# A change to a kernel

A Trainium2 kernel in raw Bass. Each change is traced through the code before it is run; then its result is given, and at the end why.

## The inputs

From the reference program:

~~~python
D_MODEL = 1024
BATCH = 1
SEQ = 1024
DEPTH = 2
MLA_HEADS = 4
MLA_Q_LORA = 256
MLA_KV_LORA = 128
MLA_NOPE = 64
MLA_ROPE = 32
MLA_V = 64
ROPE_THETA = 10000.0
LRU_WIDTH = 256
LRU_BLOCKS = 4
LRU_BLOCK_W = LRU_WIDTH // LRU_BLOCKS
CONV_WIDTH = 4
LRU_C = 8.0
SB_HEADS = 4
SB_HD = 64
HG_HEADS = 4
HG_DK = 64
HG_DV = 64
HG_CHUNK = 64
Q_BLOCK = 128
GROUP_W = MLA_HEADS * MLA_V
D_MIX = MLA_HEADS * MLA_V + LRU_WIDTH + SB_HEADS * SB_HD + HG_HEADS * HG_DV
FFN_HIDDEN = -(-8 * D_MODEL // (3 * 256)) * 256
NORM_EPS = 1e-6
MASK_VALUE = -1e30
LB_FLOOR = 1e-30
IN_WIDTHS = (MLA_Q_LORA, MLA_KV_LORA, MLA_ROPE,
             LRU_WIDTH, LRU_WIDTH,
             SB_HEADS * SB_HD, SB_HEADS * SB_HD, SB_HEADS * SB_HD,
             HG_HEADS * HG_DK, HG_HEADS * HG_DK, HG_HEADS * HG_DV, HG_HEADS * HG_DV)
D_IN = sum(IN_WIDTHS)
kernel_name = 'hybrid_parallel_mla_rglru_stickbreak_hgrn2'
~~~

The reference program's inputs, by name, type and shape:

~~~text
x: float32 [1, 1024, 1024]
positions: int32 [1, 1024]
ln1_g: float32 [2, 1024]
w_in: float32 [2, 1024, 2720]
mla_q_norm_g: float32 [2, 256]
mla_w_uq: float32 [2, 256, 384]
mla_kv_norm_g: float32 [2, 128]
mla_w_ukv: float32 [2, 128, 512]
lru_conv_w: float32 [2, 4, 256]
lru_conv_b: float32 [2, 256]
lru_w_a: float32 [2, 4, 64, 64]
lru_b_a: float32 [2, 256]
lru_w_x: float32 [2, 4, 64, 64]
lru_b_x: float32 [2, 256]
lru_lambda: float32 [2, 256]
hgrn_lb_logits: float32 [2, 256]
hgrn_norm_g: float32 [2, 256]
group_norm_g: float32 [2, 3, 256]
w_out: float32 [2, 1024, 1024]
ln2_g: float32 [2, 1024]
w_ffn_gate: float32 [2, 1024, 2816]
w_ffn_up: float32 [2, 1024, 2816]
w_ffn_down: float32 [2, 2816, 1024]
final_norm_g: float32 [1024]
~~~

## The kernel

This version passes the check below. Parts that the changes do not touch are left out, as marked.

~~~python
import math
import numpy as np
import concourse.bass as bass
from concourse import mybir
from contextlib import ExitStack
F32 = mybir.dt.float32
F32R = mybir.dt.float32r
I32 = mybir.dt.int32
U8 = mybir.dt.uint8
BF16 = mybir.dt.bfloat16
ACT = mybir.ActivationFunctionType
ALU = mybir.AluOpType
AX = mybir.AxisListType
P = 128
D = 1024
S = 1024
DEPTH = 2
KT = D // P
TT = S // P
HALF = 512
PAIRS = 2
Q_LORA, KV_LORA, NOPE, ROPE, HD = 256, 128, 64, 32, 64
# ... lines 23 to 35 left out
MLA_SCALE = (NOPE + ROPE) ** -0.5
SB_SCALE = HD ** -0.5
# ... lines 38 to 49 left out
def build(nc, x, positions, vec_table, w_in, w_uq, w_ukv, w_a, w_x, lb_logits, lam, w_out,
# ... lines 51 to 53 left out
    with ctx:
        base = (nc.sbuf_base + 31) // 32 * 32
        cursor = [base]
        def fixed(name, shape, dtype=F32):
            size = math.prod(shape[1:]) * (1 if dtype == U8 else 2 if dtype == BF16 else 4)
            t = nc.alloc_sbuf_tensor_at(name, shape, dtype, offset=cursor[0])
# ... lines 60 to 83 left out
        R0 = cursor[0]
        KB = 1024
        def at_u(name, kb, shape, dtype=F32):
            return nc.alloc_sbuf_tensor_at(name, shape, dtype, offset=U0 + kb * KB)
        def at_r(name, kb, shape, dtype=F32):
            return nc.alloc_sbuf_tensor_at(name, shape, dtype, offset=R0 + kb * KB)
# ... lines 90 to 94 left out
        ps = ctx.enter_context(nc.psum_tensor("ps", [P, 8, HALF], F32))
        def pair(p, rows=slice(0, P)):
            return ps[rows, 2 * p:2 * p + 2, :]
# ... lines 98 to 102 left out
        def sem(name):
            s = ctx.enter_context(nc.semaphore(name))
            names.append(s)
            return s
        def sems(name, n):
            return [sem(f"{name}{i}") for i in range(n)]
        def end_of_block():
            nc.all_engine_barrier(sems_to_clear=range(names[0].num, names[-1].num + 1))
        raw_loaded = sems("raw_loaded", 2)
# ... lines 112 to 114 left out
        bank_free = sems("pair_free", 4)
# ... lines 116 to 143 left out
        def product(pe, bank0, lhs, rhs, kt, before_k=None, order=None):
            order = list(range(kt)) if order is None else order
            for k in order:
                if before_k is not None:
# ... lines 148 to 150 left out
                for n, (a, b) in enumerate(((lh, rh), (lh, rl), (ll, rh))):
                    for half in range(2):
                        last = nc.tensor.matmul(ps[:, bank0 + half, :], a, b[:, half * HALF:(half + 1) * HALF],
# ... lines 154 to 161 left out
        def project_slot(pe, n, job, p, before_k=None, order=None, ahead=2):
# ... lines 163 to 165 left out
            if job is not None:
                last.then_inc(proj_done, 1)
        def norm_sems(name):
            return tuple(sem(f"{name}_{part}") for part in ("sq", "acc", "hi", "lo"))
        def norm_act(act, F, m, SQ, hi, gain):
# ... lines 171 to 174 left out
            if hi is not None:
                nc.scalar.activation(hi, h[:, m, :], ACT.Copy, scale=gain).then_inc(hi_done, 1)
# ... lines 177 to 190 left out
        def norm_pe(pe, F, ACC, p, done):
            pe.wait_ge(F[1], KT - 1)
            for half in range(2):
                last = nc.tensor.matmul(ps[:, 2 * p + half, :], ones[:, :], ACC[:, half * HALF:(half + 1) * HALF],
                                        start=True, stop=True)
            last.then_inc(done, 1)
        def norm_rs(act, p, read):
            nc.scalar.activation(wide(RS[:, :]), pair(p), ACT.Ln, scale=1.0 / D,
                                 bias=eps[:, 0:1]).then_inc(read[0], 1)
            act.wait_ge(*read)
            nc.scalar.activation(RS[:, :], RS[:, :], ACT.Exp, scale=-0.5).then_inc(rstd_ready, 1)
# ... lines 202 to 206 left out
        def load_bd_slots(sp, row0):
            for n, c in enumerate((C_HF, C_HQ)):
                src = w_in[row0:row0 + D, c:c + P].rearrange("(k p) c -> p k c", p=P)
                sp.dma_start(raw[n][:, :].rearrange("p (k c) -> p k c", c=P), src).then_inc(raw_loaded[n], 16)
        XIN = [at_u(f"x_in{i}", 32 + 4 * i, [P, D]) for i in range(TT)]
        XSQ = [at_u(f"x_sq{i}", 4 * i, [P, D]) for i in range(2)]
# ... lines 213 to 221 left out
        x_loaded = sems("x_loaded", TT)
# ... lines 223 to 234 left out
        with nc.Block() as block:
# ... lines 236 to 263 left out
            def _(dve):
# ... lines 265 to 269 left out
                for to, at in ((ident_b, K_ID), (neg_strict, K_NEGS), (neg_causal, K_NEGC)):
                    nc.vector.tensor_copy(to[:, :], CO[:, at:at + P]).then_inc(dve_step, 1)
# ... lines 272 to 314 left out
                for part in (TWO_PI_1, TWO_PI_2, TWO_PI_3):
                    turn(nc.vector.scalar_tensor_tensor(AN[:, :], RK[:, :], -part, AN[:, :], ALU.mult, ALU.add))
# ... lines 317 to 347 left out
            def _(act):
# ... lines 349 to 351 left out
                nc.scalar.activation(LV[:, 1, :], LV[:, 1, :], ACT.Exp, scale=-1.0).then_inc(lam_soft, 1)
# ... lines 353 to 368 left out
                nc.scalar.activation(XMS[:, :], XMS[:, :], ACT.Ln, scale=1.0 / D, bias=eps[:, 0:1]).then_inc(x_rs, 1)
                act.wait_ge(x_rs, 1)
                nc.scalar.activation(XMS[:, :], XMS[:, :], ACT.Exp, scale=-0.5).then_inc(x_rs, 1)
                act.wait_ge(h_written, TT)
                for m in range(KT):
                    nc.scalar.activation(uhi[:, m, :], h[:, m, :], ACT.Copy, scale=ln1(m)).then_inc(norm0[2], 1)
# ... lines 375 to 379 left out
                nc.scalar.activation(RT[0:32, :], RK[0:32, :], ACT.Sin, scale=-1.0,
# ... lines 381 to 383 left out
            def _(pe):
# ... lines 385 to 387 left out
                for half in range(2):
                    last = nc.tensor.matmul(ps[0:64, 4 + half, :], ones[0:1, 0:64],
                                            PF[0:1, half * HALF:(half + 1) * HALF], start=True, stop=True)
                last.then_inc(pos_done, 1)
                for t in range(TT):
# ... lines 393 to 395 left out
                    for k in range(KT):
                        b = 2 * (t % 2) + k // 4
                        last = nc.tensor.transpose(ps[:, b, (k % 4) * P:(k % 4 + 1) * P],
                                                   XIN[t][:, k * P:(k + 1) * P], ident)
                    last.then_inc(proj_done, 1)
                def before(k):
                    pe.wait_ge(norm0[3], k + 1)
                    if k == 4:
                        pe.wait_ge(rs_diag, 1)
                        for half in range(2):
                            last = nc.tensor.matmul(ps[:, 6 + half, :], ones[:, :],
# ... lines 407 to 416 left out
        bF, bT, bB, bM, bK, bCUM, bQ, bG, bV = (
            at_r(n, 16 + 4 * i, [P, S]) for i, n in enumerate(
# ... lines 419 to 421 left out
        SC = at_r("scores", 60, [P, NCH, 2, P])
# ... lines 423 to 487 left out
        def group_bd(l, pr):
            following = (C_HF + P, C_HQ + P, C_X + P) if pr == 0 else (C_CQ, C_CQ + P, C_CKV)
            slots = {3: C_GATE + pr * P, 4: C_HG + pr * P, 5: C_HI + pr * P}
            slots.update({6 + i: c for i, c in enumerate(following)})
# ... lines 492 to 497 left out
            with nc.Block() as block:
                @block.sync
                def _(sp):
# ... lines 501 to 505 left out
                    for W, src in ((WA, w_a), (WX, w_x)):
                        for j in range(2):
                            at = slice(64 * j, 64 * j + 64)
                            row = (l * 4 + pr * 2 + j) * 64
                            sp.dma_start(W[at, at], src[row:row + 64, :]).then_inc(gate_loaded, 16)
# ... lines 511 to 518 left out
                def _(pe):
                    def level(L, chunk):
# ... lines 521 to 524 left out
                        for j in range(2):
                            rows = slice(64 * j, 64 * j + 64)
                            last = nc.tensor.matmul(ps[:, 4 + 2 * (L % 2) + j, chunk * 64:(chunk + 1) * 64],
# ... lines 528 to 551 left out
                    for half in range(2):
                        last = nc.tensor.matmul(ps[:, half, :], CO[:, K_HEADS:K_HEADS + P],
# ... lines 554 to 560 left out
                    for half in range(2):
                        last = nc.tensor.matmul(ps[:, 2 + half, :], WX[:, :], XC[:, half * HALF:(half + 1) * HALF],
# ... lines 563 to 565 left out
                    for half in range(2):
                        last = nc.tensor.matmul(ps[:, half, :], WA[:, :], XC[:, half * HALF:(half + 1) * HALF],
# ... lines 568 to 572 left out
                    for c in range(NCH):
                        last = nc.tensor.transpose(ps[:, c // 4, (c % 4) * P:(c % 4 + 1) * P],
# ... lines 575 to 578 left out
                    def keys_transposed(k):
                        if k == 6:
                            pe.wait_ge(ke_ready, 1)
                            pe.wait_ge(sc_ready, 2 * (LEVELS - 1))
                            for c in range(NCH):
                                last = nc.tensor.transpose(ps[:, 6 + c // 4, (c % 4) * P:(c % 4 + 1) * P],
# ... lines 585 to 590 left out
                    for c in range(NCH):
                        last = nc.tensor.matmul(ps[:, 4 + c // 4, (c % 4) * P:(c % 4 + 1) * P],
                                                bM[:, c * P:(c + 1) * P], VTOK[:, c, :], start=True, stop=True)
                    last.then_inc(upd_done, 1)
                    def outputs(k):
                        if 1 <= k <= 4:
                            if k == 1:
                                pe.wait_ge(qe_ready, 1)
                            for c in (2 * k - 2, 2 * k - 1):
                                if c >= 1:
                                    pe.wait_ge(st_ready, 2 * c)
                                    nc.tensor.matmul(ps[:, 6 + c // 4, (c % 4) * P:(c % 4 + 1) * P], ST[:, c - 1, :],
                                                     bT[:, c * P:(c + 1) * P],
                                                     start=True, stop=False, skip_group_check=True)
                                for j in range(2):
                                    rows = slice(64 * j, 64 * j + 64)
                                    last = nc.tensor.matmul(ps[rows, 6 + c // 4, (c % 4) * P:(c % 4 + 1) * P],
# ... lines 608 to 611 left out
                        if k == 7:
                            pe.wait_ge(osq_ready, 1)
                            pe.wait_ge(st_ready, 2 * NCH)
                            for half in range(2):
                                last = nc.tensor.matmul(ps[:, 4 + half, :], CO[:, K_HEADS:K_HEADS + P],
# ... lines 617 to 620 left out
                def _(act):
# ... lines 622 to 634 left out
                    nc.scalar.activation(bT[:, :], bT[:, :], ACT.Exp, scale=-1.0).then_inc(f_soft, 1)
# ... lines 636 to 641 left out
                    nc.scalar.activation(bT[:, :], bT[:, :], ACT.Exp, scale=-1.0).then_inc(f_soft2, 1)
# ... lines 643 to 672 left out
                    nc.scalar.activation(TR[:, :], TR[:, :], ACT.Sigmoid, bias=col(V_BA)).then_inc(gates_ready, 1)
                    nc.scalar.activation(TI[:, :], TI[:, :], ACT.Sigmoid, bias=col(V_BX)).then_inc(gates_ready, 1)
                    act.wait_ge(bank_free[0], 3)
                    act.wait_ge(conv_step, 4)
                    nc.scalar.activation(XP[:, 0:S], bG[:, :], ACT.Sigmoid).then_inc(silu_th, 1)
                    act.wait_ge(gelu_in, 1)
                    nc.scalar.activation(GE[:, :], GE[:, :], ACT.Sigmoid, scale=2 * math.sqrt(2 / math.pi) * 0.044715)\
# ... lines 680 to 682 left out
                    nc.scalar.activation(TH[:, :], TR[:, :], ACT.Tanh, scale=bound(LB_C1)).then_inc(decay_ready, 1)
# ... lines 684 to 687 left out
                    nc.scalar.activation(XP[:, 0:S], TR[:, :], ACT.Exp, scale=bound(LB_C1)).then_inc(decay_ready, 1)
# ... lines 689 to 692 left out
                    nc.scalar.activation(TH[:, :], TH[:, :], ACT.Relu, scale=-1.0).then_inc(root_ready, 1)
# ... lines 694 to 701 left out
                    nc.scalar.activation(wide(bF[:, :]), pair(2), ACT.Ln, scale=1.0 / HD, bias=eps[:, 0:1])\
                        .then_inc(orstd, 1)
                    act.wait_ge(orstd, 1)
                    nc.scalar.activation(bF[:, :], bF[:, :], ACT.Exp, scale=-0.5).then_inc(orstd, 1)
                @block.vector
                def _(dve):
# ... lines 708 to 712 left out
                    def read(p, to):
                        nc.vector.tensor_tensor(wide(to), pair(p), wide(RS[:, :]), ALU.mult).then_inc(bank_free[p], 1)
# ... lines 715 to 738 left out
                    def level_scores(L):
# ... lines 740 to 746 left out
                        for j in range(2):
                            to = SC[:, :, j, :].rearrange("p c (b s n) -> p c b s n", s=2, n=n)[:, :, :, 1, :]
                            of = ps[:, 4 + 2 * (L % 2) + j, :].rearrange("p (c b n) -> p c b n", c=NCH, n=n)
                            nc.vector.copy_predicated(to, m.broadcast_to([P, NCH, 64 // n, n]), of)\
# ... lines 751 to 766 left out
                    for c in range(NCH):
                        at = slice(c * P, (c + 1) * P)
                        nc.vector.tensor_tensor_scan(bCUM[:, at], ones[:, :], bM[:, at], 0.0, ALU.mult, ALU.add)\
# ... lines 770 to 837 left out
                    for c in range(NCH):
                        if c >= 1:
                            dve.wait_ge(st_ready, 2 * c)
                        for j in range(2):
                            r = slice(64 * j, 64 * j + 64)
                            upd = ps[r, 4 + c // 4, (c % 4) * P + 64 * j:(c % 4) * P + 64 * j + 64]
# ... lines 844 to 886 left out
        KH = [at_u(f"mla_k{pr}", 32 * pr, [P, 2, S]) for pr in range(PAIRS)]
        QH = [at_u(f"mla_q{pr}", 32 * pr + 16, [P, 2, S]) for pr in range(PAIRS)]
# ... lines 889 to 899 left out
        JOB = {name: j for j, name in enumerate(LAT_JOBS)}
        LAT_SLOTS = ["cq0", "cq1", "ckv", "kr", "sbq0", "sbk0", "sbv0", "sbq1", "sbk1", "sbv1", "mla0", "mla1"]
        LAT_SLOTS += ["out0", "out1"]
        SLOT = {name: n for n, name in enumerate(LAT_SLOTS)}
        SLOT_END = {name: JOB.get(name, JOB["vv0"] if name == "mla0" else JOB["vv1"]) for name in LAT_SLOTS[:-2]}
        MLA_N, MLA_PE, MLA_K, MLA_V = 0, P, 512, 640
        def latents(l):
# ... lines 907 to 922 left out
            with nc.Block() as block:
                @block.sync
                def _(sp):
                    cols = {"cq0": C_CQ, "cq1": C_CQ + P, "ckv": C_CKV, "sbq0": C_SBQ, "sbq1": C_SBQ + P,
                            "sbk0": C_SBK, "sbk1": C_SBK + P, "sbv0": C_SBV, "sbv1": C_SBV + P}
                    for n, name in enumerate(LAT_SLOTS):
                        to = raw[n % 2][:, :].rearrange("p (k c) -> p k c", c=P)
                        def w_cols(c, width):
                            return w_in[bass.ds(l * D, D), c:c + width].rearrange("(k p) c -> p k c", p=P)
                        if n < 3:
                            continue
                        if name[:3] == "out":
                            m = int(name[-1])
                            parts = [(to, w_out[bass.ds(l * D, D), m * P:(m + 1) * P]
                                      .rearrange("(k p) c -> p k c", p=P))]
                        elif name in cols:
                            parts = [(to, w_cols(cols[name], P))]
                        elif name == "kr":
                            parts = []
                            for r in range(2):
                                parts += [(to[:, :, 64 * r:64 * r + 32], w_cols(C_ROPE, 32)),
                                          (to[:, :, 64 * r + 32:64 * r + 48], w_cols(C_ROPE + 16, 16)),
                                          (to[:, :, 64 * r + 48:64 * r + 64], w_cols(C_ROPE, 16))]
# ... lines 946 to 949 left out
                def _(pool):
                    dmas = [0, 0]
                    for n, name in enumerate(LAT_SLOTS):
                        if n < 3:
                            continue
                        dmas[n % 2] += 6 if name == "kr" else 12 if name.startswith("mla") else 1
                        jobs = SLOT_END[LAT_SLOTS[n - 2]] - 1
                        split_slot(pool, n, dmas[n % 2], jobs, 768 if name.startswith("mla") else 1024, ahead=3)
                @block.tensor
                def _(pe):
                    for j, name in enumerate(LAT_JOBS):
                        if j < 2:
                            continue
# ... lines 963 to 967 left out
                        elif name in ("sum_q", "sum_kv"):
                            q = name == "sum_q"
                            pe.wait_ge(lat_sq, 2 if q else 3)
                            for half in range(2):
                                at = slice(half * HALF, (half + 1) * HALF)
                                for k in range(2 if q else 1):
                                    last = nc.tensor.matmul(ps[:, 2 * p + half, :], ones[:, :], LSQ[k][:, at],
                                                            start=(k == 0), stop=(k == 1 or not q))
                            last.then_inc(proj_done, 1)
                        elif name[:2] == "vT":
# ... lines 978 to 980 left out
                            for c in range(TT):
                                last = nc.tensor.transpose(ps[:, 2 * p + c // 4, (c % 4) * P:(c % 4 + 1) * P],
                                                           src[:, c * P:(c + 1) * P], ident)
                            last.then_inc(proj_done, 1)
                        else:
                            kind, pr = name[:2], int(name[-1])
                            n = SLOT[f"mla{pr}"]
                            pe.wait_ge(slot_split, n - 2)
                            pe.wait_ge(lat_lo, 3)
                            off = {"qn": MLA_N, "qp": MLA_PE, "kn": MLA_K, "vv": MLA_V}[kind]
                            if kind in ("qn", "qp"):
# ... lines 992 to 997 left out
                def _(act):
                    def read(name, to):
                        j = JOB[name]
                        act.wait_ge(proj_done, j - 1)
                        return nc.scalar.activation(to, pair(j % 4), ACT.Copy)
# ... lines 1003 to 1008 left out
                    def latent_rs(name, width):
                        p, n = JOB[name] % 4, JOB[name] // 4 + 1
                        act.wait_ge(proj_done, JOB[name] - 1)
                        nc.scalar.activation(wide(LRS[:, :]), pair(p), ACT.Ln, scale=1.0 / width,
                                             bias=eps[:, 0:1]).then_inc(bank_free[p], 1)
                        act.wait_ge(bank_free[p], n)
                        nc.scalar.activation(LRS[:, :], LRS[:, :], ACT.Exp, scale=-0.5).then_inc(lat_rs, 1)
# ... lines 1016 to 1026 left out
                    for pr in range(PAIRS):
                        for name, to in ((f"qn{pr}", QH), (f"kn{pr}", KH)):
                            j = JOB[name]
                            act.wait_ge(proj_done, j - 1)
                            scale = MLA_SCALE if to is KH else 1.0
                            nc.scalar.activation(wide(to[pr][0:64, 0, :]), pair(j % 4, slice(0, 64)), ACT.Copy,
                                                 scale=scale).then_inc(lat_read, 1)
                            act.wait_ge(lat_read, 6 * pr + (1 if to is QH else 2))
                            nc.scalar.activation(wide(to[pr][0:64, 1, :]), pair(j % 4, slice(64, P)), ACT.Copy,
                                                 scale=scale).then_inc(bank_free[j % 4], 1)
                        done(f"vv{pr}", read(f"vv{pr}", wide(VF[pr][:, :])))
                        if pr == 0:
                            act.wait_ge(key_rope, 2)
                            for hd in range(4):
                                nc.scalar.activation(KH[hd // 2][64:96, hd % 2, :], RT[64:96, :], ACT.Copy,
                                                     scale=MLA_SCALE).then_inc(lat_read, 1)
# ... lines 1043 to 1047 left out
                def _(dve):
                    def read(name, to):
# ... lines 1050 to 1052 left out
                        nc.vector.tensor_tensor(wide(to), pair(j % 4), wide(RS[:, :]), ALU.mult)\
# ... lines 1054 to 1074 left out
                    for k in range(2):
                        dve.wait_ge(lat_hi, k + 1)
                        nc.vector.tensor_tensor(CQL[:, k, :], CQ[:, k, :], CQH[:, k, :].bitcast(F32),
                                                ALU.subtract).then_inc(lat_lo, 1)
                    dve.wait_ge(lat_rs, 2)
                    nc.vector.scalar_tensor_tensor(CKV[:, :], CKV[:, :], vecs[:, V_KVN:V_KVN + 1],
                                                   LRS[:, :], ALU.mult, ALU.mult).then_inc(lat_t, 1)
                    read("sbq1", SBQ[:, 1, :])
                    dve.wait_ge(lat_hi, 3)
                    nc.vector.tensor_tensor(CKL[:, :], CKV[:, :], CKH[:, :].bitcast(F32),
                                            ALU.subtract).then_inc(lat_lo, 1)
                    read("sbk1", SBK[:, 1, :])
                    read("sbv1", VF[1][:, :])
                    n = 1
                    for pr in range(PAIRS):
                        j = JOB[f"qp{pr}"]
                        dve.wait_ge(proj_done, j - 1)
                        for i in range(2):
                            if pr + i:
                                dve.wait_ge(rope_part, n)
                            else:
                                dve.wait_ge(key_rope, 2)
                            nc.vector.tensor_tensor(wide(QH[pr][64:96, i, :]), pair(j % 4, slice(32 * i, 32 * i + 32)),
                                                    wide(cos), ALU.mult).then_inc(rope_part, 1)
                            ins = nc.vector.tensor_tensor(wide(RTMP[64:96, :]),
                                                          pair(j % 4, slice(64 + 32 * i, 96 + 32 * i)), wide(sin),
                                                          ALU.mult)
                            if i == 0:
                                ins.then_inc(rope_part, 1)
                                n += 2
                                dve.wait_ge(rope_part, n)
                            else:
                                ins.then_inc(bank_free[j % 4], 1)
                                n += 1
                                dve.wait_ge(rope_part, n)
                                dve.wait_ge(bank_free[j % 4], j // 4 + 1)
                            nc.vector.tensor_tensor(QH[pr][64:96, i, :], QH[pr][64:96, i, :],
                                                    RTMP[64:96, :], ALU.add).then_inc(rope_part, 1)
                            n += 1
# ... lines 1114 to 1124 stand in the diff
        PTM = [[at_r(f"mla_prob_t0{j}", 40 + 4 * j, [P, TT, P]) for j in range(2)],
               [nc.alloc_sbuf_tensor_at(f"mla_prob_t1{j}", [P, TT, P], F32,
                                        offset=R0 + 64 * KB + 8 * (S + 8) + j * 4 * KB) for j in range(2)]]
        RINV = at_r("mla_inverse", 105, [P, 2, P])
        z_done = sem("z_done")
# ... lines 1130 to 1136 stand in the diff
        rinv_ready = sem("rinv_ready")
        rinv_copied = sem("rinv_copied")
        unit_done = sem("unit_done")
# ... lines 1140 to 1145 stand in the diff
            return MLA_TILES[i // PAIRS] + 1
        def queries(tile):
            return slice(tile * P, (tile + 1) * P)
        def head_rows(j):
            return slice(j * HD, (j + 1) * HD)
        Z_ROUNDS = [(i, a, min(a + HALF, sb_keys(i) * P)) for i in range(JOBS) for a in range(0, sb_keys(i) * P, HALF)]
        def rounds_of(i):
            return [(r, a, e) for r, (job, a, e) in enumerate(Z_ROUNDS) if job == i]
        def last_round(i):
            return rounds_of(i)[-1][0]
        UNITS = []
        for step_ in range(2 * JOBS + 4):
            for j_ in range(2):
                if 0 <= step_ - 2 < JOBS:
                    UNITS += [("sb", step_ - 2, j_, b) for b in range(0, sb_keys(step_ - 2), 4)]
            for j_ in range(2):
                if 0 <= step_ - JOBS - 1 < JOBS:
                    UNITS += [("mla", step_ - JOBS - 1, j_, b) for b in range(0, mla_keys(step_ - JOBS - 1), 4)]
        def units_of(kind, i, j):
            return [(u, unit[3]) for u, unit in enumerate(UNITS) if unit[:3] == (kind, i, j)]
        def last_unit(kind, i, j):
            return units_of(kind, i, j)[-1][0]
        def unit_bank(u):
            return 4 + u % 3
        def group_ac():
            with nc.Block() as block:
                @block.tensor
                def _(pe):
# ... lines 1174 to 1180 stand in the diff
                                                    SBK[head_rows(j), p, a:e], start=True, stop=True)
                        if last_part:
                            for j in range(2):
                                last = nc.tensor.matmul(ps[:, 2 * (r % 2) + j, e - a - P:e - a], ident_b[:, :],
                                                        neg_strict[:, :], start=False, stop=True,
                                                        skip_group_check=True)
                        last.then_inc(z_done, 1)
                    def mla_scores(i, j):
                        p, q_at, n = i % PAIRS, queries(MLA_TILES[i // PAIRS]), mla_keys(i) * P
# ... lines 1190 to 1196 stand in the diff
                                             KH[p][0:96, j, a:e], start=True, stop=True)
                        nc.tensor.matmul(ps[:, 2 * j + a // HALF, e - a - P:e - a], ident_b[:, :], neg_causal[:, :],
                                         start=False, stop=True, skip_group_check=True).then_inc(s_done, 1)
                    def transposes(kind, i, j, src, keys):
                        for u, b0 in units_of(kind, i, j):
                            if u >= 3:
                                pe.wait_ge(unit_read[u % 3], u // 3)
                            for b in range(b0, min(b0 + 4, keys)):
                                last = nc.tensor.transpose(ps[:, unit_bank(u), (b - b0) * P:(b - b0 + 1) * P],
                                                           src[:, b * P:(b + 1) * P], ident)
                            last.then_inc(unit_done, 1)
                    def values(kind, i, pt, v, keys):
                        for j in range(2):
                            u = last_unit(kind, i, j)
                            for at in range(max(0, u - 1), u + 1):
                                pe.wait_ge(unit_read[at % 3], at // 3 + 1)
                        for b in range(keys):
                            for j in range(2):
                                last = nc.tensor.matmul(ps[head_rows(j), 7, 0:P], v[:, i % PAIRS, b, head_rows(j)],
                                                        pt[j][:, b, :], start=(b == 0), stop=(b == keys - 1))
                        return last
                    for s in range(2 * JOBS + 3):
                        m = s - JOBS
                        parts = rounds_of(s) if s < JOBS else []
# ... lines 1221 to 1234 stand in the diff
                                pe.wait_ge(pv_read, i)
                            values("sb", i, PTS[i % 2], SBV, sb_keys(i)).then_inc(pv_done, 1)
                        for j in range(2):
                            if 0 <= m < JOBS:
                                mla_scores(m, j)
                            if 1 <= m <= JOBS:
                                pe.wait_ge(pm_ready, 2 * (m - 1) + j + 1)
                                transposes("mla", m - 1, j, PM[(m - 1) % 2][j], mla_keys(m - 1))
                        if 2 <= m < JOBS + 2:
                            i = m - 2
                            pe.wait_ge(pv_read, JOBS + i)
                            pe.wait_ge(rinv_ready, i + 1)
                            for j in range(2):
                                nc.tensor.matmul(ps[head_rows(j), 7, P:2 * P],
                                                 RSUM[:, i % 4, 2 + j:3 + j].broadcast_to([P, HD]), ident,
                                                 start=True, stop=True)
                            values("mla", i, PTM[i % 2], MV, mla_keys(i)).then_inc(pv_done, 1)
                @block.vector
# ... lines 1253 to 1262 stand in the diff
                            dve.wait_ge(unit_done, u + 1)
                            nc.vector.tensor_copy(pt[0][:, b0:b1, :].rearrange("p b c -> p (b c)"),
                                                  ps[:, unit_bank(u), 0:(b1 - b0) * P]).then_inc(unit_read[u % 3], 1)
                    def negative_max(i, j):
                        dve.wait_ge(s_done, 2 * i + j + 1)
                        if i >= 2:
                            dve.wait_ge(pm_ready, 2 * (i - 2) + j + 1)
                        nc.vector.tensor_reduce(NM[:, i % 2, j:j + 1],
                                                pair(j).rearrange("p b n -> p (b n)")[:, 0:mla_keys(i) * P],
                                                AX.X, ALU.max, negate=True).then_inc(nm_ready, 1)
                    for s in range(2 * JOBS + 4):
                        m = s - JOBS
                        if 4 <= s < JOBS + 4:
                            i = s - 4
                            dve.wait_ge(pv_done, i + 1)
# ... lines 1278 to 1291 stand in the diff
                            nc.vector.tensor_tensor(YA[:, i % PAIRS, queries(MLA_TILES[i // PAIRS])], ps[:, 7, 0:P],
                                                    RINV[:, i % 2, :], ALU.mult).then_inc(pv_read, 1)
                        if 0 <= m < JOBS:
                            negative_max(m, 0)
# ... lines 1296 to 1302 stand in the diff
                            dve.wait_ge(pm_ready, 2 * i + 2)
                            if i >= 4:
                                dve.wait_ge(pv_done, JOBS + i - 3)
                            nc.vector.reciprocal(RSUM[:, i % 4, 2:4], RSUM[:, i % 4, 0:2]).then_inc(rinv_ready, 1)
                        if 0 <= m < JOBS:
                            negative_max(m, 1)
# ... lines 1309 to 1333 stand in the diff
                        if i >= 2:
                            act.wait_ge(unit_done, last_unit("mla", i - 2, j) + 1)
                        if i >= 4:
                            act.wait_ge(rinv_ready, i - 3)
                        nc.scalar.activation(PM[i % 2][j][:, 0:n], pair(j).rearrange("p b n -> p (b n)")[:, 0:n],
                                             ACT.Exp, bias=NM[:, i % 2, j:j + 1],
                                             accum_out=RSUM[:, i % 4, j:j + 1]).then_inc(pm_ready, 1)
                    nc.scalar.preload_act_table_set("sigmoid_and_others")
                    for s in range(2 * JOBS + 4):
# ... lines 1343 to 1367 stand in the diff
                            if i >= 2:
                                act.wait_ge(pv_read, JOBS + i - 1)
                            nc.scalar.activation(RINV[:, i % 2, :], ps[:, 7, P:2 * P], ACT.Copy)\
                                .then_inc(rinv_copied, 1)
                        if 0 <= m < JOBS:
                            probabilities(m, 0)
# ... lines 1374 to 1383 stand in the diff
        ACC2 = at_r("acc2", 72, [P, S])
        GSQ = [at_u(f"group_square{t}", 32 + 4 * t, [P, S]) for t in range(6)]
        GRS = [at_r(f"group_rs{g}", 64 + 4 * g, [P, S]) for g in range(3)]
        U2H = at_r("u2_hi", 0, [P, KT, S], F32R)
        U2L = [at_r(f"u2_lo{k}", 80 + 4 * k, [P, S], F32R) for k in range(6)] + \
              [at_u(f"u2_lo{k}", 4 * (k - 6), [P, S], F32R) for k in range(6, KT)]
        HIDH = [at_r("hidden_hi0", 64, [P, 2, S], F32R), at_u("hidden_hi1", 8, [P, 2, S], F32R)]
        HIDL = [at_r("hidden_lo0", 72, [P, 2, S], F32R), at_u("hidden_lo1", 16, [P, 2, S], F32R)]
        HT = [at_u(f"hidden{i}", 24 + 4 * i, [P, S]) for i in range(2)]
        DRAW = [at_u(f"down_raw{i}", 32 + 4 * i, [P, D]) for i in range(2)]
        DHI = [at_u(f"down_hi{i}", 40 + 4 * i, [P, D], F32R) for i in range(2)]
        DLO = [at_u(f"down_lo{i}", 48 + 4 * i, [P, D], F32R) for i in range(2)]
        LHI = [at_r(f"last_hi{i}", 4 * i, [P, D], F32R) for i in range(2)]
        LLO = [at_r(f"last_lo{i}", 8 + 4 * i, [P, D], F32R) for i in range(2)]
        SQ3 = [at_r(f"sq3_{i}", 80 + 4 * i, [P, S]) for i in range(2)]
        ACC3 = at_r("acc3", 88, [P, S])
        h_loaded = sem("h_loaded")
        vecs_loaded = sem("vecs_loaded")
        group_sq = sems("group_sq", 3)
        group_rs = sem("group_rs")
        group_scaled = sem("group_scaled")
        mix_hi = sem("mix_hi")
        mix_lo = sem("mix_lo")
        down_loaded = sems("down_loaded", 2)
        down_hi = sem("down_hi")
        down_split = sem("down_split")
        down_done = sem("down_done")
        silu_done = sem("silu_done")
        ht_ready = sem("ht_ready")
        norm2 = norm_sems("norm2")
        norm3 = norm_sems("norm3")
        hid_hi = sem("hid_hi")
        hid_lo = sem("hid_lo")
        J_OUT, J_GATE0, J_NORM, J_FFN = 3, 11, 12, 12
        CHUNKS = FFN // 256
        GROUPS = [(YB, 2), (YA, 0), (YC, 4)]
        MIX_ORDER = [6, 7, 2, 3, 0, 1, 4, 5]
        def ffn_pair(q, i=None):
            return (J_GATE0 if is_first(i) and q == 0 else J_FFN + q) % 4
# ... lines 1423 to 1432 left out
        def output_ffn(l):
            last_layer = l == DEPTH - 1
            def load_gate_up(sp, i, q):
                src = (w_gate, w_up)[q % 2]
                to = raw[q % 2][:, :].rearrange("p (k c) -> p k c", c=P)
                sp.wait_ge(slot_split, 4 * i + (KT + q - 3))
                sp.dma_start(to, src[bass.ds(l * D, D), bass.ds(i * 256 + (q // 2) * P, P)]
# ... lines 1440 to 1503 left out
            def dve_down(dve, i, after=None):
                for m in range(KT):
# ... lines 1506 to 1509 left out
                    if after is not None and m >= 1:
                        after(m - 1)
            with nc.Block() as block:
# ... lines 1513 to 1593 left out
                def _(pe):
                    def group_sum(g):
                        tile = GROUPS[g][1]
                        pe.wait_ge(group_sq[g], 2)
                        for half in range(2):
                            for t in range(2):
                                last = nc.tensor.matmul(ps[:, 2 * g + half, :], ones[:, :],
# ... lines 1601 to 1603 left out
                    def mixed(m, tiles):
                        j = J_OUT + m
                        lhs = slot_lhs(m)
                        for k in tiles:
# ... lines 1608 to 1610 left out
                            for n, (a, b) in enumerate(((lh, rh), (lh, rl), (ll, rh))):
                                for half in range(2):
                                    last = nc.tensor.matmul(ps[:, 2 * (j % 4) + half, :], a,
# ... lines 1614 to 1657 left out
                def _(act):
# ... lines 1659 to 1661 left out
                    def group_scale(g):
                        act.wait_ge(proj_done, g + 1)
                        nc.scalar.activation(wide(GRS[g][:, :]), pair(g), ACT.Ln, scale=1.0 / GROUP_W,
                                             bias=eps[:, 0:1]).then_inc(bank_free[g], 1)
                        act.wait_ge(bank_free[g], 1)
                        nc.scalar.activation(GRS[g][:, :], GRS[g][:, :], ACT.Exp, scale=-0.5).then_inc(group_rs, 1)
# ... lines 1668 to 1701 left out
                def _(dve):
# ... lines 1703 to 1711 left out
                    for g, (y, tile) in enumerate(GROUPS):
# ... lines 1713 to 1741 left out
        OT = at_u("out_tokens", 0, [P, TT, D])
# ... lines 1743 to 1745 left out
        def final():
            with nc.Block() as block:
                @block.sync
                def _(sp):
                    for k in range(KT):
                        sp.wait_ge(out_ready, k + 1)
                        at = slice(k * P, (k + 1) * P)
                        sp.dma_start(out.rearrange("(t p) f -> p t f", p=P)[:, :, at], OT[:, :, at])\
# ... lines 1754 to 1756 left out
                def _(pe):
                    for k in range(KT):
# ... lines 1759 to 1761 left out
                        for t in range(TT):
                            last = nc.tensor.transpose(ps[:, 2 * (k % 4) + t // 4, (t % 4) * P:(t % 4 + 1) * P],
# ... lines 1764 to 1818 left out
def kernel(x, positions, ln1_g, w_in, mla_q_norm_g, mla_w_uq, mla_kv_norm_g, mla_w_ukv,
# ... lines 1820 to 1836 left out
    ap = {name: nc.dram_tensor(name, a.shape, mybir.dt.from_np(a.dtype), kind="ExternalInput").ap()
          for name, a in arrays.items()}
    out = nc.dram_tensor("out", (S, D), F32, kind="ExternalOutput").ap()
# ... lines 1840 to 1842 left out
~~~

## The check

Each version is built for the chip and then run in the instruction-level simulator with its race detector on. The run must end, and the outputs must be finite and agree with the reference within bounds. A version can fail by a data race, a semaphore race, a deadlock, NaN or inf, wrong values, a read of memory that it has not written, or a refusal by the build. The simulator fills memory that was never written with NaN and refuses most reads of bytes that still belong to an earlier tile.

## Change 1, to the kernel above

~~~diff
--- before.py
+++ after.py
@@ -1114,11 +1114,9 @@
         SB_TILES = [1, 3, 5, 7, 6, 4, 2, 0]
         MLA_TILES = [2, 4, 6, 7, 5, 3, 1, 0]
         JOBS = PAIRS * TT
-        KEEP = [[nc.alloc_sbuf_tensor_at(f"sb_keep{i}{j}", [P, S + 8], F32,
-                                         offset=R0 + 64 * KB + (2 * i + j) * 4 * (S + 8)) for j in range(2)]
+        KEEP = [nc.alloc_sbuf_tensor_at(f"sb_keep{i}", [P, 2, S + 8], F32, offset=R0 + 64 * KB + i * 8 * (S + 8))
                 for i in range(3)]
-        BW = [[at_u(f"sb_weight{i}{j}", kb, [P, S]) for j, kb in enumerate(at)]
-              for i, at in enumerate(((8, 12), (24, 28), (40, 44)))]
+        BW = [at_u(f"sb_weight{i}", 16 * i + 8, [P, 2, S]) for i in range(3)]
         PTS = [[at_r(f"sb_weight_t{i}{j}", 89 + 8 * i + 4 * j, [P, TT, P]) for j in range(2)] for i in range(2)]
         PM = [[at_u(f"mla_prob0{j}", 56 + 4 * j, [P, S]) for j in range(2)],
               [at_r(f"mla_prob1{j}", 32 + 4 * j, [P, S]) for j in range(2)]]
@@ -1130,7 +1128,7 @@
         z_read = sem("z_read")
         one_set = sem("one_set")
         scan_done = sem("scan_done")
-        w_ready = sem("w_ready")
+        w_ready = sems("w_ready", 2)
         s_done = sem("s_done")
         nm_ready = sem("nm_ready")
         pm_ready = sem("pm_ready")
@@ -1140,6 +1138,8 @@
         unit_read = sems("unit_read", 3)
         pv_done = sem("pv_done")
         pv_read = sem("pv_read")
+        def on_vector(i, j):
+            return j == 0 and sb_keys(i) >= 7
         def sb_keys(i):
             return SB_TILES[i // PAIRS] + 1
         def mla_keys(i):
@@ -1174,7 +1174,7 @@
                     def z_round(i, r, a, e):
                         p, q_at = i % PAIRS, queries(SB_TILES[i // PAIRS])
                         if r >= 2:
-                            pe.wait_ge(z_read, 4 * (r - 1))
+                            pe.wait_ge(z_read, 2 * (r - 1))
                         last_part = r == last_round(i)
                         for j in range(2):
                             last = nc.tensor.matmul(ps[:, 2 * (r % 2) + j, 0:e - a], SBQ[head_rows(j), p, q_at],
@@ -1190,7 +1190,7 @@
                         if i >= 1:
                             pe.wait_ge(pm_ready, 2 * (i - 1) + j + 1)
                         else:
-                            pe.wait_ge(z_read, 4 * len(Z_ROUNDS))
+                            pe.wait_ge(z_read, 2 * len(Z_ROUNDS))
                         for a in range(0, n, HALF):
                             e = min(n, a + HALF)
                             nc.tensor.matmul(ps[:, 2 * j + a // HALF, 0:e - a], QH[p][0:96, j, q_at],
@@ -1221,14 +1221,14 @@
                         for n, (r, a, e) in enumerate(parts):
                             z_round(s, r, a, e)
                             if n == 0 and s >= 2:
-                                pe.wait_ge(w_ready, 2 * (s - 2) + 1)
-                                transposes("sb", s - 2, 0, BW[(s - 2) % 3][0], sb_keys(s - 2))
+                                pe.wait_ge(w_ready[0], s - 1)
+                                transposes("sb", s - 2, 0, BW[(s - 2) % 3][:, 0, :], sb_keys(s - 2))
                         if JOBS <= s < JOBS + 2:
-                            pe.wait_ge(w_ready, 2 * (s - 2) + 1)
-                            transposes("sb", s - 2, 0, BW[(s - 2) % 3][0], sb_keys(s - 2))
+                            pe.wait_ge(w_ready[0], s - 1)
+                            transposes("sb", s - 2, 0, BW[(s - 2) % 3][:, 0, :], sb_keys(s - 2))
                         if 2 <= s < JOBS + 2:
-                            pe.wait_ge(w_ready, 2 * (s - 2) + 2)
-                            transposes("sb", s - 2, 1, BW[(s - 2) % 3][1], sb_keys(s - 2))
+                            pe.wait_ge(w_ready[1], s - 1)
+                            transposes("sb", s - 2, 1, BW[(s - 2) % 3][:, 1, :], sb_keys(s - 2))
                         if 3 <= s < JOBS + 3:
                             i = s - 3
                             if i >= 1:
@@ -1253,10 +1253,17 @@
                 def _(dve):
                     def scan(i, j):
                         n = sb_keys(i) * P
-                        t = KEEP[i % 3][j][:, S - n:S][:, ::-1]
-                        dve.wait_ge(z_read, 4 * last_round(i) + j + 1)
+                        t = KEEP[i % 3][:, j, S - n:S][:, ::-1]
+                        dve.wait_ge(z_read, 2 * last_round(i) + 1)
                         nc.vector.tensor_tensor_scan(t, t, ones[:, 0:1].broadcast_to([P, n]), 1.0,
                                                      ALU.mult, ALU.mult).then_inc(scan_done, 1)
+                        if on_vector(i, j):
+                            dve.wait_ge(scan_done, 2 * i + j + 1)
+                            dve.wait_ge(one_set, 3)
+                            dve.wait_ge(z_read, 2 * last_round(i) + 2)
+                            nc.vector.tensor_tensor(BW[i % 3][:, j, 0:n], BW[i % 3][:, j, 0:n],
+                                                    KEEP[i % 3][:, j, S - n + 1:S + 1], ALU.mult)\
+                                .then_inc(w_ready[j], 1)
                     def copies(kind, i, pt, keys):
                         for u, b0 in units_of(kind, i, 0):
                             b1 = min(b0 + 4, keys)
@@ -1278,14 +1285,8 @@
                             nc.vector.tensor_copy(YC[:, i % PAIRS, queries(SB_TILES[i // PAIRS])],
                                                   ps[:, 7, 0:P]).then_inc(pv_read, 1)
                         if 1 <= s <= JOBS:
-                            scan(s - 1, 0)
-                        if 2 <= s < JOBS + 2:
-                            i = s - 2
-                            if i >= 2:
-                                dve.wait_ge(pv_done, i - 1)
-                            copies("sb", i, PTS[i % 2], sb_keys(i))
-                        if 1 <= s <= JOBS:
-                            scan(s - 1, 1)
+                            for j in range(2):
+                                scan(s - 1, j)
                         if 3 <= m < JOBS + 3:
                             i = m - 3
                             dve.wait_ge(rinv_copied, i + 1)
@@ -1296,7 +1297,8 @@
                         if 1 <= m <= JOBS:
                             i = m - 1
                             if i == 1:
-                                dve.wait_ge(w_ready, 2 * JOBS - 4)
+                                for j in range(2):
+                                    dve.wait_ge(w_ready[j], JOBS - 2)
                             if i >= 2:
                                 dve.wait_ge(pv_done, JOBS + i - 1)
                             copies("mla", i, PTM[i % 2], mla_keys(i))
@@ -1309,25 +1311,32 @@
                 @block.gpsimd
                 def _(pool):
                     for i in range(3):
-                        for j in range(2):
-                            nc.gpsimd.memset(KEEP[i][j][:, S:S + 8], 1.0).then_inc(one_set, 1)
-                    pool.wait_ge(one_set, 6)
+                        nc.gpsimd.memset(KEEP[i][:, :, S:S + 8], 1.0).then_inc(one_set, 1)
+                    pool.wait_ge(one_set, 3)
                     for i in range(JOBS):
                         n = sb_keys(i) * P
                         for j in range(2):
-                            pool.wait_ge(z_read, 4 * last_round(i) + j + 3)
+                            if on_vector(i, j):
+                                continue
+                            pool.wait_ge(z_read, 2 * last_round(i) + 2)
                             pool.wait_ge(scan_done, 2 * i + j + 1)
-                            nc.gpsimd.tensor_tensor(BW[i % 3][j][:, 0:n], BW[i % 3][j][:, 0:n],
-                                                    KEEP[i % 3][j][:, S - n + 1:S + 1], ALU.mult).then_inc(w_ready, 1)
+                            nc.gpsimd.tensor_tensor(BW[i % 3][:, j, 0:n], BW[i % 3][:, j, 0:n],
+                                                    KEEP[i % 3][:, j, S - n + 1:S + 1], ALU.mult)\
+                                .then_inc(w_ready[j], 1)
                 @block.scalar
                 def _(act):
-                    def copies(kind, i, pt, keys):
-                        for u, b0 in units_of(kind, i, 1):
+                    def copies(kind, i, j, pt, keys):
+                        for u, b0 in units_of(kind, i, j):
                             b1 = min(b0 + 4, keys)
                             act.wait_ge(unit_done, u + 1)
-                            nc.scalar.activation(pt[1][:, b0:b1, :].rearrange("p b c -> p (b c)"),
+                            nc.scalar.activation(pt[j][:, b0:b1, :].rearrange("p b c -> p (b c)"),
                                                  ps[:, unit_bank(u), 0:(b1 - b0) * P], ACT.Copy)\
                                 .then_inc(unit_read[u % 3], 1)
+                    def weights_copied(i, j):
+                        if 0 <= i < JOBS:
+                            if i >= 2 and j == 0:
+                                act.wait_ge(pv_done, i - 1)
+                            copies("sb", i, j, PTS[i % 2], sb_keys(i))
                     def probabilities(i, j):
                         n = mla_keys(i) * P
                         act.wait_ge(nm_ready, 2 * i + j + 1)
@@ -1343,25 +1352,24 @@
                         m = s - JOBS
                         if s < JOBS:
                             n = sb_keys(s) * P
-                            for r, a, e in rounds_of(s):
+                            for part, (r, a, e) in enumerate(rounds_of(s)):
                                 act.wait_ge(z_done, r + 1)
-                                for to, sign in ((KEEP, -1.0), (BW, 1.0)):
+                                if part == 0 and s >= 3:
                                     for j in range(2):
-                                        if s >= 3 and to is KEEP:
-                                            act.wait_ge(w_ready, 2 * (s - 3) + j + 1)
-                                        if s >= 3 and to is BW:
-                                            act.wait_ge(unit_done, last_unit("sb", s - 3, j) + 1)
-                                        at = S - n if to is KEEP else 0
-                                        nc.scalar.activation(to[s % 3][j][:, at + a:at + e],
-                                                             ps[:, 2 * (r % 2) + j, 0:e - a], ACT.Sigmoid,
-                                                             scale=sign * SB_SCALE).then_inc(z_read, 1)
+                                        act.wait_ge(w_ready[j], s - 2)
+                                        act.wait_ge(unit_done, last_unit("sb", s - 3, j) + 1)
+                                for to, at, sign in ((KEEP, S - n, -1.0), (BW, 0, 1.0)):
+                                    nc.scalar.activation(to[s % 3][:, :, at + a:at + e],
+                                                         ps[:, 2 * (r % 2):2 * (r % 2) + 2, 0:e - a], ACT.Sigmoid,
+                                                         scale=sign * SB_SCALE).then_inc(z_read, 1)
+                                if part == 0:
+                                    weights_copied(s - 2, 0)
                         if s == JOBS:
                             exp_and_ln()
+                        if JOBS <= s < JOBS + 2:
+                            weights_copied(s - 2, 0)
                         if 2 <= s < JOBS + 2:
-                            i = s - 2
-                            if i >= 2:
-                                act.wait_ge(pv_done, i - 1)
-                            copies("sb", i, PTS[i % 2], sb_keys(i))
+                            weights_copied(s - 2, 1)
                         if 3 <= m < JOBS + 3:
                             i = m - 3
                             act.wait_ge(pv_done, JOBS + i + 1)
@@ -1374,10 +1382,11 @@
                         if 1 <= m <= JOBS:
                             i = m - 1
                             if i == 1:
-                                act.wait_ge(w_ready, 2 * JOBS - 4)
+                                for j in range(2):
+                                    act.wait_ge(w_ready[j], JOBS - 2)
                             if i >= 2:
                                 act.wait_ge(pv_done, JOBS + i - 1)
-                            copies("mla", i, PTM[i % 2], mla_keys(i))
+                            copies("mla", i, 1, PTM[i % 2], mla_keys(i))
                         if 0 <= m < JOBS:
                             probabilities(m, 1)
         SQ2 = [at_r(f"sq2_{i}", 64 + 4 * i, [P, S]) for i in range(2)]
~~~

### Trace

1. Inventory, in diff order.
 - `KEEP`: six tiles become three `[P, 2, S + 8]` at `R0 + 64 * KB + i * 8 * (S + 8)`. `BW`: six tiles become three `[P, 2, S]` at `16 * i + 8` KB.
 - `w_ready`: one semaphore becomes two, indexed by j.
 - `on_vector(i, j)`: new name, j == 0 and at least 7 key blocks.
 - PE: `z_read` thresholds go from 4 to 2 per round; the waits before transposes use `w_ready[j] >= s - 1`.
 - DVE: `scan` waits on `2 * last_round(i) + 1` and gains a multiply into BW; the "sb" copies are removed; the wait at i == 1 is split by j.
 - Pool: three memsets, `one_set` to 3, the `on_vector` jobs skipped.
 - ACT: one activation per (tile, round) over two banks; it makes both "sb" copies through `weights_copied`; the waits at s >= 3 move to part 0.

2. Addresses. Old KEEP[i][j] stood at (2i+j)*4*1032 bytes; the new half j is at i*8256 + j*4128, the same bytes. It ends at 64 KB + 24768 B, about 88.2 KB, below PTS at 89 KB. BW stands at 8, 24 and 40 KB, 8 KB each, as in the old pairs (8,12), (24,28), (40,44). No byte moves.

3. Operands. The activation reads `ps[:, 2 * (r % 2):2 * (r % 2) + 2, 0:e - a]`, two banks, and writes `[P, 2, e-a]` in SBUF; partitions come from dim 0 and the later dims stay in the row. The DVE multiply has two SBUF inputs, both from partition 0. The pool touches SBUF only. These are legal.

4. z_read arithmetic. Each round increments twice: KEEP gives 2r+1, BW gives 2r+2. PE round r reuses the bank pair of round r-2, whose BW read brings the count to 2(r-2)+2 = 2(r-1), the wait written. `scan` needs KEEP of the last round: 2*last_round+1. The multiply needs BW: +2. `mla_scores` waits for all 2*len. Each value fits, and only ACT increments `z_read`.

5. Removed DVE copies. Their wait `pv_done >= i - 1` is now in `weights_copied` at j == 0, ahead of both halves on ACT. At s = 6 ACT copies job 4 and waits for `pv_done` 3, the values of job 2, the previous user of PTS[0]. Increments of `unit_read[u % 3]` for these units now come only from ACT. At part 0 ACT also checks `unit_done` of both halves of job s-3 before BW is overwritten. Closed by those lines.

6. Could the new order deadlock? At s = 8 PE issues round 0 of job 8, then transposes job 6 half 0 after `w_ready[0] >= 7`. The multiply for job 6 needs `z_read` from ACT step 6, which lies behind ACT's copies of job 4 half 0; PE step 6 supplies them. Units: job 6 has two per half over three banks. The second unit of half 1 reuses the bank of half 0's first, copied by ACT after part 0 and before part 1. PE's round 1 lies before the half 1 transposes, so ACT part 1 can run. For s = JOBS and JOBS+1 the copies follow the same order. No cycle appears.

7. `one_set`: column S of KEEP is written by the memsets; the pool and DVE both wait for 3. The reads of `S - n + 1:S + 1` are covered.

8. Who increments `w_ready[0]`? SB_TILES gives key blocks 2,2,4,4,6,6,8,8,7,7,5,5,3,3,1,1 for jobs 0..15. `on_vector` holds for jobs 6, 7, 8 and 9. So jobs 0–5 come from the pool, 6–9 from DVE, 10–15 from the pool. A count means "jobs up to k-1" only if the increments come in job order across the two engines. `w_ready[1]` is the pool's alone and is sound.

9. Handover 9 to 10: the pool for job 10 half 0 waits for `scan_done >= 21`, DVE's scan of job 10, which stands behind the job 9 multiply on the same strict-FIFO queue. In order.

10. Handover 5 to 6: is DVE's increment for job 6 ordered after the pool's for job 5 half 0? DVE does scan(5,0) and scan(5,1) at its step 6, and scan(6,0) at step 7. Ahead of that stands `pv_done >= 4`, the values of job 3 from PE step 6. PE step 6 has waited for `w_ready[0] >= 5` and `w_ready[1] >= 5`, which is job 4. The multiply then waits for its own `scan_done`, for `one_set`, and for `z_read` of job 6. ACT step 6 waited for `w_ready[j] >= 4`, which is job 3, and copied job 4 half 0. None of these waits covers the pool's multiply for job 5 half 0.

11. What that allows: after job 4 `w_ready[0]` is 5. The pool may still be working on the 768 columns of job 5 half 0 while DVE increments for job 6, taking the count to 6. PE at step 7 waits for `w_ready[0] >= s - 1` = 6 and then transposes BW[2] half 0, job 5. Either increment can meet that wait. If DVE's comes first, PE reads BW[2] while the pool writes it. ACT at step 8 has the same wait, `w_ready[j] >= 6`, before it rewrites KEEP[2] and BW[2].

12. Does timing hide it? The pool starts job 5 half 0 once job 4 half 1 is done, about when PE goes on to the job 4 transposes and the job 3 values. DVE then still has the YC copy, a scan over 1024 columns and a multiply over 1024. The Trainium skill puts a two-input GPSIMD op near 2.6 cycles per element, about 1.7 µs for 768. The pool probably finishes first, so the values may well be right; but that is timing, and no wait states it.

13. Rest of the block: `w_ready[j] >= JOBS - 2` = 14 before the "mla" copies of job 1 covers KEEP[1]'s last user, job 13. By then the counts have passed the 9 to 10 handover, and the total is in order.

14. Weighing: layouts, `z_read` counts and unit banks hold. The one fault is `w_ready[0]`, incremented by the pool and DVE with nothing ordering job 5 before job 6, while PE waits for the value between them. A detector that asks which increments can meet a wait should report it on any schedule; the data race on BW[2] needs an unlucky one. The forecast is a semaphore race.

Verdict before the run: it fails with a semaphore race (chance of passing: 17 in 100).

### Result

The version failed with a semaphore race.

~~~text
SemaphoreRace: DVE (I-4340) increments semaphore 207:w_ready0 from 6 to 7 and is not ordered after PE (I-3291)'s wait for it >= 6, which can be met by Pool (I-4685) (incremented it to 6) and also by this update: on hardware the wait may pass after either.
~~~

## Trying a fix

Steps 10 and 11 found this: the message's DVE increment of `w_ready0` from 6 to 7 is job 6, Pool's to 6 is job 5, and PE's wait for 6 precedes job 5's transposes. DVE must wait for Pool's increment; later handovers already hold by step 9.

~~~diff
--- before.py
+++ after.py
@@ -1261,4 +1261,5 @@
                             dve.wait_ge(scan_done, 2 * i + j + 1)
                             dve.wait_ge(one_set, 3)
+                            dve.wait_ge(w_ready[j], i)
                             dve.wait_ge(z_read, 2 * last_round(i) + 2)
                             nc.vector.tensor_tensor(BW[i % 3][:, j, 0:n], BW[i % 3][:, j, 0:n],
~~~

For job 6 the wait for 6 can only be met by Pool's six increments, so DVE's seventh follows them; jobs 7 to 9 wait for counts that DVE itself completes. Deadlock is the new risk, but Pool's job 5 half 0 needs only `scan_done` 11 and the `z_read` of job 5, both from earlier steps. A second fault, such as a disputed handover from job 9 to job 10, seems unlikely. Chance of passing: 87 in 100.

The patched version passed the check.

The pass confirms that ordering DVE's first increment behind Pool's job 5 removes the reported race; handover 9 to 10 also stood without a wait of its own. It is a cure, though the version was not run on a chip. It makes DVE's job 6 multiply wait for Pool's job 5 half 0; a semaphore of DVE's own would not need that wait. For jobs 7 to 9 the wait only repeats DVE's own order.

## Why change 1 failed

The rule follows the message: an increment that a `>=` wait did not count is safe when it is ordered after the wait, or after the increments that the wait counted; it races when it is ordered after neither and the wait can also be met by it in place of a counted one. Before the change Pool alone incremented `w_ready`, in program order, so a count named its jobs.

A chip could be harmed: by the code, if DVE overtook Pool, PE could transpose `BW[2]` half 0 before Pool's product is complete (not run; timing makes it unlikely).

The trace in hindsight. The forecast was right. Step 8 found the two producers, and steps 10 and 11 decided it. The recount of the jobs, the 768 columns, the `pv_done` chain and the `KEEP` and `BW` addresses agrees. Step 9 holds too: the patched version leaves the handover from job 9 to job 10 as it was and passes. Step 12 rests on an estimate of timing; the run agrees as far as Pool reaching 6 first. The failing result leaves the deadlock argument of step 6 unsettled for the failing version itself, though the patched version keeps that order of copies and ran to the end.

To carry over. When part of a loop's work moves to a second engine that increments the same semaphore, check at each handover, for each wait on that semaphore, that every increment that the wait does not count is ordered after that wait or after the increments that the wait counts; otherwise add that order, or give each producer its own semaphore and count.
